# Two hybrid convolution, state-space and recurrent blocks with FFNs, 256 tokens

A Trainium2 kernel in Tile, and a series of changes to it. Each change is traced through the code, then its result is given.

`block_kernel` does not issue instructions directly: the `Engine` wrappers record each call into a `Recorder`, which derives dependencies from overlapping tile regions. `schedule` then lists the ops one at a time with a cost model, per-tag slot counts and priorities, and `run` issues them in that order under `tc.manual_schedule()`. Weight units stream by DMA into three `raw` buffers, ScalarE copies them into `hi`, VectorE subtracts to get `lo`, and TensorE forms three float32r products per matmul into PSUM. Most intermediate activations live in the `u` tiles, and the depthwise convolution works in `cv` and `pr` tiles at a priority set back by `LATER`. Tile generates the semaphores and gives each tile its slot at its first write.

## The inputs

The reference program's inputs, by name, type and shape:

~~~text
x: float32 [1, 256, 1024]
mix_pre_g: float32 [1, 1024]
w_in: float32 [1, 1024, 10272]
gate_b: float32 [1, 2048]
glu_b: float32 [1, 2048]
conv_dw_w: float32 [1, 31, 1024]
conv_dw_b: float32 [1, 1024]
conv_ln_g: float32 [1, 1024]
conv_ln_b: float32 [1, 1024]
conv_pw_w: float32 [1, 1024, 1024]
conv_pw_b: float32 [1, 1024]
ssm_conv_w: float32 [1, 4, 4096]
ssm_conv_b: float32 [1, 4096]
dt_bias: float32 [1, 32]
a_log: float32 [1, 32]
d_skip: float32 [1, 32]
ssm_norm_g: float32 [1, 2048]
ssm_out_w: float32 [1, 2048, 1024]
w_out: float32 [1, 1024, 1024]
mix_post_g: float32 [1, 1024]
ffn_pre_g: float32 [1, 1024]
w_gate_up: float32 [1, 1024, 5632]
w_down: float32 [1, 2816, 1024]
ffn_post_g: float32 [1, 1024]
norm1_g_2: float32 [1, 1024]
w_in_2: float32 [1, 1024, 3584]
lru_conv_w_2: float32 [1, 4, 1024]
lru_conv_b_2: float32 [1, 1024]
lru_wa_2: float32 [1, 16, 64, 64]
lru_ba_2: float32 [1, 1024]
lru_wx_2: float32 [1, 16, 64, 64]
lru_bx_2: float32 [1, 1024]
lru_lambda_2: float32 [1, 1024]
sc_conv_w_2: float32 [1, 3, 512]
w_out_2: float32 [1, 1536, 1024]
norm2_g_2: float32 [1, 1024]
w_up_2: float32 [1, 1024, 6144]
ffn_conv_w_2: float32 [1, 3, 6144]
w_down_2: float32 [1, 3072, 1024]
final_g_2: float32 [1024]
~~~

## The kernel

This version passes the check below.

~~~python
from collections import deque
from contextlib import ExitStack, contextmanager
from functools import partial
import concourse.bass as bass
import concourse.tile as tile
from concourse import mybir
from concourse._compat import with_exitstack
F32 = mybir.dt.float32
F32R = mybir.dt.float32r
BF16 = mybir.dt.bfloat16
AF = mybir.ActivationFunctionType
ALU = mybir.AluOpType
PSUM = bass.MemoryType.PSUM
P = 128
T = 256
DM = 1024
FH = 2816
DFF = 3072
RMS_EPS = 1e-6
LN_EPS = 1e-5
OFF_Z, OFF_XBC, OFF_DT, OFF_GATE = 2048, 4096, 8192, 8224
AHEAD = 1
UBUFS = 30
NPROD = 4
LATER = 200.0
RATE = 1.5
DELAY = 4
XLATE = 0.0
SOON = 20.0
TOL = 100.0
TABLE_US = 3.0
COLS = [
    ("mix_pre_g", 8), ("glu_b", 16), ("conv_dw_w", 31 * 8), ("conv_dw_b", 8),
    ("conv_ln_g", 8), ("conv_ln_b", 8), ("conv_pw_b", 8), ("ssm_conv_w", 4 * 32),
    ("ssm_conv_b", 32), ("gate_b", 16), ("d_skip", 16), ("ssm_norm_g", 16),
    ("dt_bias", 1), ("a_log", 1),
    ("lru_conv_w_2", 4 * 8), ("lru_conv_b_2", 8), ("lru_ba_2", 8), ("lru_bx_2", 8),
    ("lru_lambda_2", 8), ("sc_conv_w_2", 3 * 4), ("ffn_conv_w_2", 3 * 48),
]
COFF, _n = {}, 0
for _name, _w in COLS:
    COFF[_name] = _n
    _n += _w
NCOL = _n
K8 = [(0, 4), (4, 4)]
K12 = [(8, 4), (0, 4), (4, 4)]
K22 = [(0, 2)] + [(k, 4) for k in range(2, 22, 4)]
K24 = [(k, 4) for k in range(0, 24, 4)]
K_ID, K_LOW, K_MASK, K_E, K_SEL, K_N = 0, 128, 256, 384, 416, 432
def free_size(ap):
    n = 1
    for d in ap.shape[1:]:
        n *= d
    return n
def cost_ns(eng, method, args, kw):
    out = args[0]
    n = free_size(out)
    if eng == "pe":
        if method == "transpose":
            return 0.8333 * n
        lhs = args[1]
        if lhs.dtype == BF16:
            return 0.4167 * n
        if lhs.dtype == F32R:
            return (0.4167 if n >= 256 else 1.6667) * n
        return (1.6667 if free_size(lhs) > 64 else 0.9) * n
    if eng == "act":
        t = (51 if args[1].space == PSUM else 93) + 0.8333 * n
        t += 93 * sum(isinstance(kw.get(k), bass.AP) for k in ("bias", "scale"))
        return t + (92 if "accum_out" in kw else 0)
    if eng == "dve":
        if method == "scalar_tensor_tensor":
            return (129 if isinstance(args[2], bass.AP) else 67) + 1.042 * n
        if method == "tensor_scalar":
            return (129 if isinstance(args[2], bass.AP) else 67) + 0.52 * n
        if method in ("tensor_copy", "memset"):
            return 67 + 0.52 * n
        return 67 + (6.3 if method == "reciprocal" else 1.042) * n
    return 100 + 0.9 * n
class Op:
    __slots__ = ("i", "eng", "ns", "calls", "prio", "deps", "tiles", "func", "dma")
class Recorder:
    LATENCY = 130.0
    TABLES = {AF.Exp: 1, AF.Sigmoid: 2, AF.Silu: 3, AF.Gelu_apprx_tanh: 4, AF.Sqrt: 5}
    def __init__(self, nc):
        self.nc, self.ops, self.clock, self.offset, self.group = nc, [], 0.0, 0.0, None
        self.seen, self.open = {}, False
        self.tensors = {}
    def engine(self, key, eng):
        return Engine(self, key, eng)
    @contextmanager
    def shift(self, us):
        old, self.offset = self.offset, self.offset + us
        yield
        self.offset = old
    @contextmanager
    def block(self):
        self.open, self.group = True, None
        yield
        self.open, self.group = False, None
    def region(self, ap):
        t = ap.tensor
        row = 1
        for d in t.shape[1:]:
            row *= d
        if ap.space == PSUM:
            return (0, 128, 0, row)
        p, f = divmod(ap.offset, row)
        last = f + sum((n - 1) * s for s, n in ap.ap[1:])
        return (p, p + ap.ap[0][1], f, last + 1)
    def add(self, key, eng, method, args, kw):
        outs = [args[0]] + ([kw["accum_out"]] if "accum_out" in kw else [])
        ins = [x for x in (*args[1:], *(v for k, v in kw.items() if k != "accum_out")) if isinstance(x, bass.AP)]
        dma = method == "dma_start"
        ns = 60.0 if dma else cost_ns(key, method, args, kw)
        if self.open and self.group is not None:
            op = self.group
            op.ns += ns
        else:
            op = Op()
            op.i, op.eng, op.ns, op.calls, op.deps, op.tiles = len(self.ops), key, ns, [], set(), set()
            op.prio = self.clock + self.offset
            op.func = args[2] if key == "act" and not dma else None
            op.dma = 0
            self.ops.append(op)
            self.group = op
        if dma:
            op.dma = 4 * free_size(args[0]) * args[0].shape[0]
        op.calls.append((eng, method, args, kw))
        if key == "pe":
            self.clock += ns / 1000
        for aps, w in ((ins, False), (outs, True)):
            for ap in aps:
                t = ap.tensor
                if not hasattr(t, "tag_meta"):
                    continue
                self.tensors[t.name] = t
                op.tiles.add(t.name)
                r = self.region(ap)
                kept = []
                for o, q, ow in self.seen.setdefault(t.name, []):
                    hit = q[0] < r[1] and r[0] < q[1] and q[2] < r[3] and r[2] < q[3]
                    if hit and (w or ow) and o != op.i:
                        op.deps.add(o)
                    inside = r[0] <= q[0] and q[1] <= r[1] and r[2] <= q[2] and q[3] <= r[3]
                    if not (w and inside):
                        kept.append((o, q, ow))
                if (op.i, r, w) not in kept:
                    kept.append((op.i, r, w))
                self.seen[t.name] = kept
    def schedule(self):
        ops = self.ops
        succ, wait = [[] for _ in ops], [len(o.deps) for o in ops]
        for o in ops:
            for d in o.deps:
                succ[d].append(o.i)
        users, order, slots, where = {}, {}, {}, {}
        for o in ops:
            for t in sorted(o.tiles):
                if t not in users:
                    tag = self.tensors[t].tag
                    slots.setdefault(tag, [0.0] * self.tensors[t].tag_meta.bufs)
                    where[t] = tag
                    order.setdefault(tag, []).append(t)
                users[t] = users.get(t, 0) + 1
        ready, end, start = [0.0] * len(ops), [0.0] * len(ops), [0.0] * len(ops)
        placed, last_use = set(), {}
        free = {}
        able = {}
        for o in ops:
            able.setdefault(o.eng, set())
            free[o.eng] = 0.0
            if not wait[o.i]:
                able[o.eng].add(o.i)
        table, dma_free, left = 0, 0.0, len(ops)
        out = []
        def slot_time(new):
            s = 0.0
            for tag in {where[t] for t in new}:
                mine = [t for t in new if where[t] == tag]
                earlier = min(order[tag].index(t) for t in mine)
                if len(slots[tag]) < earlier + len(mine):
                    return None
                s = max(s, sorted(slots[tag])[len(mine) - 1])
            return s
        while left:
            best = None
            for e, ids in able.items():
                cand = []
                for i in ids:
                    o = ops[i]
                    s = max(free[e], ready[i])
                    if best is not None and s > best[0] + TOL:
                        continue
                    new = [t for t in o.tiles if t not in placed]
                    if new:
                        q = slot_time(new)
                        if q is None:
                            continue
                        s = max(s, q)
                    cand.append((s, i))
                if not cand:
                    continue
                m = min(cand)[0]
                pick = None
                for s, i in cand:
                    if s <= m + TOL:
                        o = ops[i]
                        p = o.prio
                        if e == "act" and o.func in self.TABLES and self.TABLES[o.func] != table:
                            p += TABLE_US
                        if pick is None or (p, i) < pick[:2]:
                            pick = (p, i, s)
                if best is None or pick[2] < best[0]:
                    best = (pick[2], pick[1], e)
            if best is None:
                raise RuntimeError("no instruction can be placed")
            s, i, e = best
            o = ops[i]
            ns = o.ns
            if e == "act":
                f = self.TABLES.get(o.func)
                if f is not None and f != table:
                    table, ns = f, ns + 1283
                elif o.func == AF.Tanh and table in (0, 5):
                    table, ns = 1, ns + 1283
            start[i], free[e] = s, s + ns
            end[i] = s + ns
            if o.dma:
                dma_free = max(dma_free, s + 1500) + o.dma / 360
                end[i] = dma_free + 500
            able[e].discard(i)
            for t in o.tiles - placed:
                placed.add(t)
                slots[where[t]].remove(min(slots[where[t]]))
                order[where[t]].remove(t)
            for t in o.tiles:
                users[t] -= 1
                last_use[t] = max(last_use.get(t, 0.0), end[i])
                if not users[t]:
                    slots[where[t]].append(last_use[t] + 50)
            for j in succ[i]:
                lat = 0.0 if ops[j].eng == e == "pe" else self.LATENCY
                ready[j] = max(ready[j], end[i] + lat)
                wait[j] -= 1
                if not wait[j]:
                    able[ops[j].eng].add(j)
            out.append(o)
            left -= 1
        self.span, self.start, self.end_of = max(end), start, end
        return out
    def issue(self, call):
        eng, method, args, kw = call
        return getattr(eng, method)(*args, **kw)
    def run(self, tc):
        with tc.manual_schedule():
            for o in self.schedule():
                for call in o.calls:
                    self.issue(call)
class Engine:
    def __init__(self, rec, key, eng):
        self.rec, self.key, self.eng = rec, key, eng
    def __getattr__(self, method):
        return partial(self.put, method)
    def put(self, method, *args, **kw):
        self.rec.add(self.key, self.eng, method, args, kw)
@with_exitstack
def block_kernel(ctx: ExitStack, tc: tile.TileContext, a: dict, out: bass.AP):
    nc = tc.nc
    rec = Recorder(nc)
    act, dve, pe = rec.engine("act", nc.scalar), rec.engine("dve", nc.vector), rec.engine("pe", nc.tensor)
    sync, pool = rec.engine("sp", nc.sync), rec.engine("pool", nc.gpsimd)
    cp = ctx.enter_context(tc.tile_pool(name="cp", bufs=1))
    wp = ctx.enter_context(tc.tile_pool(name="wp", bufs=3))
    hp = ctx.enter_context(tc.tile_pool(name="hp", bufs=4))
    bp = ctx.enter_context(tc.tile_pool(name="bp", bufs=7))
    tp = ctx.enter_context(tc.tile_pool(name="tp", bufs=9))
    sp = ctx.enter_context(tc.tile_pool(name="sp", bufs=16))
    cvp = ctx.enter_context(tc.tile_pool(name="cvp", bufs=4))
    prp = ctx.enter_context(tc.tile_pool(name="prp", bufs=2))
    up = ctx.enter_context(tc.tile_pool(name="up", bufs=UBUFS))
    pa = ctx.enter_context(tc.tile_pool(name="pa", bufs=4, space=PSUM))
    pm = ctx.enter_context(tc.tile_pool(name="pm", bufs=4, space=PSUM))
    cnt = [0]
    def nm(s):
        cnt[0] += 1
        return f"{s}{cnt[0]}"
    def u(dt=F32, shape=(P, 2, T)):
        return up.tile(list(shape), dt, tag="u", name=nm("u"))
    def big(dt=F32, shape=(P, DM)):
        return bp.tile(list(shape), dt, tag="b", name=nm("b"))
    def row(dt=F32, shape=(64, T)):
        return tp.tile(list(shape), dt, tag="t", name=nm("t"))
    def small(n):
        return sp.tile([P, n], F32, tag="s", name=nm("s"))
    def acc():
        return pa.tile([P, 2, T], F32, tag="acc", name=nm("acc"))
    def misc(shape=(P, 2, T), dt=F32):
        return pm.tile(list(shape), dt, tag="m", name=nm("m"))
    def flat(t):
        return t.rearrange("p a b -> p (a b)")
    units = []
    def cols_unit(w, k0, nk, c0):
        units.append((nk, [(slice(0, 512), w[k0 * P:(k0 + nk) * P, c0:c0 + 512])]))
    def pair_unit(w, k0, nk, c0, c1):
        units.append((nk, [
            (slice(0, 256), w[k0 * P:(k0 + nk) * P, c0:c0 + 256]),
            (slice(256, 512), w[k0 * P:(k0 + nk) * P, c1:c1 + 256]),
        ]))
    w_in, w_in_2 = a["w_in"], a["w_in_2"]
    for g in range(4):
        for k in (0, 4):
            pair_unit(w_in, k, 4, 256 * g, 1024 + 256 * g)
    def w_in_group(c):
        for k in (0, 4):
            cols_unit(w_in, k, 4, c)
    for g in range(4):
        w_in_group(OFF_XBC + 2048 + 512 * g)
    for g in range(4):
        w_in_group(OFF_Z + 512 * g)
        w_in_group(OFF_XBC + 512 * g)
    for g in range(4):
        w_in_group(OFF_GATE + 512 * g)
    for g in range(2):
        for k in (0, 4, 8, 12):
            cols_unit(a["ssm_out_w"], k, 4, 512 * g)
    for g in range(2):
        for k in (0, 4):
            cols_unit(a["conv_pw_w"], k, 4, 512 * g)
    for k in (0, 4):
        for c in range(2):
            cols_unit(a["w_out"], k, 4, 512 * c)
    for g in range(11):
        for k in (0, 4):
            pair_unit(a["w_gate_up"], k, 4, 256 * g, FH + 256 * g)
    for k, n in K22:
        for c in range(2):
            cols_unit(a["w_down"], k, n, 512 * c)
    for c in (1024, 0, 512, 2560, 3072, 2048, 1536):
        for k in (0, 4):
            cols_unit(w_in_2, k, 4, c)
    for k, n in K12:
        for c in range(2):
            cols_unit(a["w_out_2"], k, n, 512 * c)
    for g in range(12):
        for k in (0, 4):
            pair_unit(a["w_up_2"], k, 4, 256 * g, DFF + 256 * g)
    for k, n in K24:
        for c in range(2):
            cols_unit(a["w_down_2"], k, n, 512 * c)
    wt = {}
    issued, taken = [0], [0]
    def ahead(n):
        while issued[0] < min(n, len(units)):
            i = issued[0]
            nk, parts = units[i]
            raw = wp.tile([P, 4, 512], F32, tag="raw", name=f"raw{i}")
            hi = wp.tile([P, 4, 512], F32R, tag="hi", name=f"hi{i}")
            lo = wp.tile([P, 4, 512], F32R, tag="lo", name=f"lo{i}")
            for cs, src in parts:
                sync.dma_start(raw[:, :nk, cs], src.rearrange("(k p) c -> p k c", p=P))
            act.activation(hi[:, :nk], raw[:, :nk], AF.Copy)
            dve.tensor_tensor(lo[:, :nk], raw[:, :nk], hi[:, :nk].bitcast(F32), ALU.subtract)
            wt[i] = (hi, lo, nk)
            issued[0] += 1
    def take():
        i = taken[0]
        taken[0] += 1
        ahead(i + 1 + AHEAD)
        return wt.pop(i)
    steps, credit = deque(), [0.0]
    def hook():
        credit[0] += RATE
        while steps and credit[0] >= 1.0:
            steps.popleft()()
            credit[0] -= 1.0
        credit[0] = min(credit[0], RATE)
    def mm3(ps, lh, ll, rh, rl, start, stop):
        pe.matmul(ps, lh, rh, start=start, stop=False, skip_group_check=True)
        pe.matmul(ps, ll, rh, start=False, stop=False, skip_group_check=True)
        pe.matmul(ps, lh, rl, start=False, stop=stop, skip_group_check=True)
    def a_group(h, nu):
        ps = (acc(), acc())
        for i in range(nu):
            hi, lo, nk = take()
            last = i == nu - 1
            for c in range(4):
                cs = slice(c * P, (c + 1) * P)
                o = ps[c // 2][:, c % 2]
                with rec.block():
                    for k in range(nk):
                        hh, hl = h[4 * i + k]
                        s0 = i == 0 and k == 0 and c % 2 == 0
                        pe.matmul(o, hi[:, k, cs], hh, start=s0, stop=False, skip_group_check=True)
                        pe.matmul(o, hi[:, k, cs], hl, start=False, stop=False, skip_group_check=True)
                with rec.block():
                    for k in range(nk):
                        pe.matmul(o, lo[:, k, cs], h[4 * i + k][0], start=False, stop=last and k == nk - 1, skip_group_check=True)
                hook()
        return ps
    def b_part(o, w, h, k0, t, first, last):
        hi, lo, nk = w
        ts = slice(t * P, (t + 1) * P)
        with rec.block():
            for k in range(nk):
                hh, hl = h[k0 + k]
                pe.matmul(o, hh[:, ts], hi[:, k], start=first and k == 0, stop=False, skip_group_check=True)
                pe.matmul(o, hl[:, ts], hi[:, k], start=False, stop=False, skip_group_check=True)
        with rec.block():
            for k in range(nk):
                pe.matmul(o, h[k0 + k][0][:, ts], lo[:, k], start=False, stop=last and k == nk - 1, skip_group_check=True)
    def b_pair(h):
        w = [take(), take()]
        ps = [flat(acc()) for _ in range(2)]
        for t in range(2):
            for i in range(2):
                b_part(ps[t], w[i], h, 4 * i, t, i == 0, i == 1)
        return ps
    def b_all(h, k_units, done):
        ps = [[flat(acc()) for _ in range(2)] for _ in range(2)]
        for i, (k0, _) in enumerate(k_units[:-1]):
            for c in range(2):
                w = take()
                for t in range(2):
                    b_part(ps[t][c], w, h, k0, t, i == 0, False)
        w = [take(), take()]
        warm = small(1)
        act.activation(warm, w[0][0][:, 0, 0:1].bitcast(F32), AF.Sqrt, scale=0.0)
        for t in range(2):
            for c in range(2):
                b_part(ps[t][c], w[c], h, k_units[-1][0], t, False, True)
            done(t, ps[t])
    def split(src):
        hi, lo = u(F32R), u(F32R)
        act.activation(hi, src, AF.Copy)
        dve.tensor_tensor(lo, src, hi.bitcast(F32), ALU.subtract)
        return [(hi[:, i], lo[:, i]) for i in range(2)]
    def new_h():
        hi = [hp.tile([P, 4, T], F32R, tag="h", name=nm("h")) for _ in range(2)]
        lo = [hp.tile([P, 4, T], F32R, tag="h", name=nm("h")) for _ in range(2)]
        return hi, lo, [(hi[k // 4][:, k % 4], lo[k // 4][:, k % 4]) for k in range(8)]
    xt = [big(), big()]
    kc = cp.tile([P, K_N], F32, name="kc")
    pc = cp.tile([P, NCOL], F32, name="pc")
    for t in range(2):
        sync.dma_start(xt[t], a["x"][t * P:(t + 1) * P, :])
    act.dma_start(kc, a["consts"])
    act.dma_start(pc, a["cols"])
    def col(name, i, rows=P):
        return pc[:rows, COFF[name] + i:COFF[name] + i + 1]
    ident = kc[:, K_ID:K_ID + P]
    low = kc[:, K_LOW:K_LOW + P]
    ones = cp.tile([P, P], F32, name="ones")
    dve.memset(ones, 1.0)
    eps = cp.tile([P, 3], F32, name="eps")
    dve.memset(eps[:, 0:1], RMS_EPS)
    dve.memset(eps[:, 1:2], LN_EPS)
    dve.memset(eps[:, 2:3], 4.0 * RMS_EPS)
    idb = cp.tile([P, P], BF16, name="idb")
    mkb = cp.tile([P, 2, P], BF16, name="mkb")
    er = cp.tile([64, 32], F32R, name="er")
    def rstd_of(ss, n, scale, e=0):
        sd, rs = small(n), small(n)
        act.activation(sd, ss, AF.Sqrt, bias=eps[:, e:e + 1], scale=scale)
        dve.reciprocal(rs, sd)
        return rs
    def sum_sq(dst, src):
        junk = u(F32, (P, 512))
        act.activation(junk, src, AF.Square, accum_out=dst)
    def norm_col(parts, e=0):
        ss, s1 = small(2), small(1)
        for c in range(2):
            sum_sq(ss[:, c:c + 1], parts[c])
        dve.tensor_tensor(s1, ss[:, 0:1], ss[:, 1:2], ALU.add)
        return rstd_of(s1, 1, 1.0 / DM, e)
    def diag(rs):
        d = row(F32, (P, P))
        dve.tensor_scalar(d, ident, rs, None, ALU.mult)
        return d
    def put_t(src, hi, lo, c, t, dg=None):
        ps = misc((P, 4, P))
        ts = slice(t * P, (t + 1) * P)
        for k in range(4):
            x = src[:, k * P:(k + 1) * P]
            if dg is None:
                pe.transpose(ps[:, k], x, ident)
            else:
                pe.matmul(ps[:, k], x, dg, start=True, stop=True, skip_group_check=True)
        act.activation(hi[c][:, :, ts], ps, AF.Copy)
        dve.tensor_tensor(lo[c][:, :, ts], ps, hi[c][:, :, ts].bitcast(F32), ALU.subtract)
    def softplus(dst, v, mk):
        e, rc, z, z2, q, mx = mk(), mk(), mk(), mk(), mk(), mk()
        act.activation(e, v, AF.Abs)
        act.activation(e, e, AF.Exp, scale=-1.0)
        dve.tensor_scalar(rc, e, 2.0, None, ALU.add)
        dve.reciprocal(rc, rc)
        dve.tensor_tensor(z, e, rc, ALU.mult)
        dve.tensor_tensor(z2, z, z, ALU.mult)
        dve.tensor_scalar(q, z2, 1.0 / 15.0, None, ALU.mult)
        for c in (13.0, 11.0, 9.0, 7.0, 5.0, 3.0):
            dve.scalar_tensor_tensor(q, q, 1.0 / c, z2, ALU.add, ALU.mult)
        dve.scalar_tensor_tensor(q, q, 1.0, z, ALU.add, ALU.mult)
        dve.tensor_scalar(mx, v, 0.0, None, ALU.max)
        dve.scalar_tensor_tensor(dst, q, 2.0, mx, ALU.mult, ALU.add)
    def load_row(name):
        r = big()
        sync.dma_start(r, a[name].to_broadcast([P, DM]))
        return r
    ahead(AHEAD)
    hi, lo, h = new_h()
    ss = small(2)
    act.activation(big(), xt[0], AF.Square, accum_out=ss[:, 0:1])
    dve.scalar_tensor_tensor(big(), xt[1], 1.0, xt[1], ALU.mult, ALU.mult, accum_out=ss[:, 1:2])
    rs = rstd_of(ss, 2, 1.0 / DM)
    dg = [diag(rs[:, t:t + 1]) for t in range(2)]
    for c2 in range(4):
        ps = misc()
        for c in range(2):
            for t in range(2):
                pe.matmul(ps[:, c, t * P:(t + 1) * P], xt[t][:, (2 * c2 + c) * P:(2 * c2 + c + 1) * P], dg[t],
                          start=True, stop=True, skip_group_check=True)
        for c in range(2):
            k = 2 * c2 + c
            g = col("mix_pre_g", k)
            act.activation(h[k][0], ps[:, c], AF.Identity, scale=g)
            dve.scalar_tensor_tensor(h[k][1], ps[:, c], g, h[k][0].bitcast(F32), ALU.mult, ALU.subtract)
    dve.tensor_copy(idb, ident)
    for r in range(2):
        dve.tensor_copy(mkb[:, r], kc[:, K_MASK:K_MASK + P])
    act.activation(er, kc[:64, K_E:K_E + 32], AF.Copy)
    wd, wdh, wdl = big(F32, (P, 8, P)), big(F32R, (P, 8, P)), big(F32R, (P, 8, P))
    pool.memset(wd, 0.0)
    for r in range(2):
        sync.dma_start(wd[:, :, 32 * r:32 * r + 32], w_in[:, OFF_DT:OFF_DT + 32].rearrange("(k p) c -> p k c", p=P))
    act.activation(wdh, wd, AF.Copy)
    dve.tensor_tensor(wdl, wd, wdh.bitcast(F32), ALU.subtract)
    ps = misc()
    for k in range(8):
        mm3(ps[:, 0], wdh[:, k], wdl[:, k], h[k][0], h[k][1], k == 0, k == 7)
    dv, dt, adt, acs = row(), row(), row(), row()
    act.activation(dv, ps[:64, 0], AF.Identity, bias=col("dt_bias", 0, 64))
    softplus(dt, dv, row)
    an = small(1)
    act.activation(an[:64], col("a_log", 0, 64), AF.Exp)
    dve.tensor_scalar(adt, dt, an[:64], -1.0, ALU.mult, ALU.mult)
    for c in range(2):
        cs = slice(c * P, (c + 1) * P)
        dve.tensor_tensor_scan(acs[:, cs], ones[:64], adt[:, cs], 0.0, ALU.mult, ALU.add)
    ah = row(F32R)
    act.activation(ah, acs, AF.Copy)
    st = cp.tile([64, 3, P], F32R, name="st")
    for seg, c in ((0, 1), (1, 0), (2, 1)):
        cs = slice(c * P, (c + 1) * P)
        dve.tensor_copy(st[:32, seg], ah[:32, cs].bitcast(F32))
        dve.tensor_tensor(st[32:64, seg], acs[32:64, cs], ah[32:64, cs].bitcast(F32), ALU.subtract)
    ps = misc((P, 6, 32))
    for i, (src, c) in enumerate(((dt, 0), (dt, 1), (acs, 1), (acs, 0), (adt, 0))):
        pe.transpose(ps[:, i], src[:32, c * P:(c + 1) * P], ident[:32, :32])
    tok = cp.tile([P, 5, 32], F32, name="tok")
    dve.tensor_copy(tok, ps[:, :5])
    bias = cp.tile([P, 3, 32], F32, name="bias")
    dve.tensor_scalar(bias[:, 0:2], tok[:, 2:4], -1.0, None, ALU.mult)
    ps = misc((P, 1, 32))
    pe.matmul(ps[:, 0], low, tok[:, 4], start=True, stop=True)
    dve.tensor_copy(bias[:, 2], ps[:, 0])
    cv, v = [], []
    def tap(k, ct):
        y, x = cv[ct // 2][:, ct % 2], v[ct // 2][:, ct % 2]
        w = col("conv_dw_w", 31 * ct + k)
        if k == 30:
            act.activation(y, x, AF.Identity, scale=w, bias=col("conv_dw_b", ct))
        else:
            s = 30 - k
            dve.scalar_tensor_tensor(y[:, s:], x[:, :T - s], w, y[:, s:], ALU.mult, ALU.add)
    def tap2(k, i):
        s = 30 - k
        pr = prp.tile([P, 2, T], F32, tag="pr", name=nm("pr"))
        for c in range(2):
            act.activation(pr[:, c, s:], v[i][:, c, :T - s], AF.Copy, scale=col("conv_dw_w", 31 * (2 * i + c) + k))
        dve.tensor_tensor(cv[i][:, :, s:], cv[i][:, :, s:], pr[:, :, s:], ALU.add)
    def conv_taps(i):
        cv.append(cvp.tile([P, 2, T], F32, tag="cv", name=nm("cv")))
        for k in range(30, -1, -1):
            if k < 30 and (k * NPROD) // 30 != ((k + 1) * NPROD) // 30:
                tap2(k, i)
            else:
                tap(k, 2 * i)
                tap(k, 2 * i + 1)
    for g in range(4):
        pv, pg = a_group(h, 2)
        sg, vt = u(), u()
        for c in range(2):
            act.activation(sg[:, c], pg[:, c], AF.Sigmoid, bias=col("glu_b", 8 + 2 * g + c))
        for c in range(2):
            dve.scalar_tensor_tensor(vt[:, c], pv[:, c], col("glu_b", 2 * g + c), sg[:, c], ALU.add, ALU.mult)
        v.append(vt)
        with rec.shift(LATER):
            conv_taps(g)
    xbc = {}
    def xbc_group(g):
        for b, ps in enumerate(a_group(h, 2)):
            y = u()
            for c in range(2):
                ct = 4 * g + 2 * b + c
                w = [col("ssm_conv_w", 4 * ct + k) for k in range(4)]
                act.activation(y[:, c], ps[:, c], AF.Identity, scale=w[3], bias=col("ssm_conv_b", ct))
            for k in (2, 1, 0):
                for c in range(2):
                    s = 3 - k
                    dve.scalar_tensor_tensor(y[:, c, s:], ps[:, c, :T - s], col("ssm_conv_w", 4 * (4 * g + 2 * b + c) + k),
                                             y[:, c, s:], ALU.mult, ALU.add)
            o = u()
            with rec.shift(XLATE):
                act.activation(o, y, AF.Silu)
            xbc[2 * g + b] = o
    live = {}
    def ssd_prep(g):
        xs = xbc[g]
        bt, ct = xbc[8 + g // 2][:, g % 2], xbc[12 + g // 2][:, g % 2]
        pg = misc((P, 512))
        pe.matmul(pg[:, 0:128], bt[:, P:], ct[:, P:], start=True, stop=True, skip_group_check=True)
        pe.matmul(pg[:, 128:384], bt[:, :P], ct, start=True, stop=True, skip_group_check=True)
        gs = u(F32, (P, 512))
        act.activation(gs[:, :384], pg[:, :384], AF.Copy)
        px = misc()
        for c in range(2):
            for s in range(2):
                pe.transpose(px[:, s, c * P:(c + 1) * P], xs[:, c, s * P:(s + 1) * P], ident)
        xd = u()
        for s in range(2):
            for r in range(4):
                hs = slice(64 * r, 64 * r + 64)
                act.activation(xd[:, s, hs], px[:, s, hs], AF.Copy, scale=tok[:, s, 4 * g + r:4 * g + r + 1])
        live[g] = (gs, xd)
    def ssd_a(g, r):
        hd = 4 * g + r
        pd = misc((P, 512))
        pe.matmul(pd[:, :384], er[:, hd:hd + 1].to_broadcast([64, P]), flat(st), start=True, stop=False, skip_group_check=True)
        pe.matmul(pd[:, :256], idb, flat(mkb), start=False, stop=True, skip_group_check=True)
        d = u(F32, (P, 512))
        for i in range(3):
            ss = slice(i * P, (i + 1) * P)
            act.activation(d[:, ss], pd[:, ss], AF.Exp, bias=bias[:, i, hd:hd + 1])
        dve.tensor_tensor(d[:, :384], d[:, :384], live[g][0][:, :384], ALU.mult)
        live[g, r] = d
    def ssd_b(g, r):
        if r == 0:
            live[g, "y"] = misc()
        py, xd, m = live[g, "y"], live[g][1], live.pop((g, r))
        o = py[64 * (r % 2):64 * (r % 2) + 64, r // 2]
        hs = slice(64 * r, 64 * r + 64)
        pe.matmul(o, xd[:, 0, hs], m[:, 128:384], start=True, stop=False, skip_group_check=True)
        pe.matmul(o[:, P:], xd[:, 1, hs], m[:, 0:128], start=False, stop=True, skip_group_check=True)
    def ssd_end(g):
        xs, py = xbc[g], live.pop((g, "y"))
        live.pop(g)
        for c in range(2):
            dve.scalar_tensor_tensor(xs[:, c], xs[:, c], col("d_skip", 2 * g + c), py[:, c], ALU.mult, ALU.add)
        dve.tensor_tensor(xs, xs, zt[g], ALU.mult)
    def ssd_steps(g):
        a, b = [partial(ssd_a, g, r) for r in range(4)], [partial(ssd_b, g, r) for r in range(4)]
        return [partial(ssd_prep, g), a[0], a[1], b[0], a[2], b[1], a[3], b[2], b[3], partial(ssd_end, g)]
    hy = [None] * 16
    def ssd_norm(g0):
        ps = misc()
        for g in range(g0, g0 + 4):
            sq = u()
            act.activation(sq, xbc[g], AF.Square)
            for c in range(2):
                pe.matmul(ps[:4, 0], kc[:, K_SEL + 4 * (g - g0):K_SEL + 4 * (g - g0) + 4], sq[:, c],
                          start=g == g0 and c == 0, stop=g == g0 + 3 and c == 1)
        sd, rs = row(F32, (4, T)), row(F32, (4, T))
        act.activation(sd, ps[:4, 0], AF.Sqrt, bias=eps[:4, 0:1], scale=1.0 / 256)
        dve.reciprocal(rs, sd)
        live["rs", g0] = rs
    def ssd_scale(g):
        pb = misc()
        pe.matmul(pb[:, 0], ident[:4, g % 4:g % 4 + 1].to_broadcast([4, P]), live["rs", g // 4 * 4], start=True, stop=True)
        for c in range(2):
            dve.scalar_tensor_tensor(xbc[g][:, c], xbc[g][:, c], col("ssm_norm_g", 2 * g + c), pb[:, 0], ALU.mult, ALU.mult)
        hy[2 * g:2 * g + 2] = split(xbc[g])
    gt = []
    half_b = small(16)
    dve.tensor_scalar(half_b, pc[:, COFF["gate_b"]:COFF["gate_b"] + 16], 0.5, None, ALU.mult)
    def gate_group(g):
        for b, ps in enumerate(a_group(h, 2)):
            o = u()
            for c in range(2):
                act.activation(o[:, c], ps[:, c], AF.Tanh, scale=0.5, bias=half_b[:, 4 * g + 2 * b + c:4 * g + 2 * b + c + 1])
            if g < 2:
                act.activation(o, o, AF.Identity, bias=ones[:, 0:1])
            gt.append(o)
    zt = []
    def z_group(g):
        for ps in a_group(h, 2):
            z = u()
            act.activation(z, ps, AF.Silu)
            zt.append(z)
    for g in range(4, 8):
        xbc_group(g)
    for g in range(4):
        z_group(g)
        xbc_group(g)
        steps.extend([lambda: None] * DELAY + ssd_steps(2 * g) + ssd_steps(2 * g + 1))
        if g % 2 == 1:
            steps.append(partial(ssd_norm, 2 * g - 2))
            steps.extend(partial(ssd_scale, i) for i in range(2 * g - 2, 2 * g + 2))
    for g in range(4):
        gate_group(g)
    while steps:
        steps.popleft()()
    ps = misc()
    for ct in range(8):
        pe.matmul(ps[:, 0], ones, cv[ct // 2][:, ct % 2], start=ct == 0, stop=ct == 7)
    mu = row(F32, (P, T))
    act.activation(mu, ps[:, 0], AF.Copy, scale=1.0 / DM)
    ps = misc()
    for i in range(4):
        dve.tensor_tensor(cv[i], cv[i], mu.unsqueeze(1).to_broadcast([P, 2, T]), ALU.subtract)
        sq = u()
        act.activation(sq, cv[i], AF.Square)
        for c in range(2):
            pe.matmul(ps[:, 0], ones, sq[:, c], start=i == 0 and c == 0, stop=i == 3 and c == 1)
    sd, rs = row(F32, (P, T)), row(F32, (P, T))
    act.activation(sd, ps[:, 0], AF.Sqrt, bias=eps[:, 1:2], scale=1.0 / DM)
    dve.reciprocal(rs, sd)
    hc = []
    for i in range(4):
        dve.tensor_tensor(cv[i], cv[i], rs.unsqueeze(1).to_broadcast([P, 2, T]), ALU.mult)
        for c in range(2):
            act.activation(cv[i][:, c], cv[i][:, c], AF.Silu, scale=col("conv_ln_g", 2 * i + c), bias=col("conv_ln_b", 2 * i + c))
        hc.extend(split(cv[i]))
    for g in range(2):
        for b, ps in enumerate(a_group(hy, 4)):
            o = gt[4 + 2 * g + b]
            dve.scalar_tensor_tensor(o, o, 1.0, ps, ALU.add, ALU.mult)
    hm = []
    for g in range(2):
        for b, ps in enumerate(a_group(hc, 2)):
            i = 2 * g + b
            o = gt[i]
            for c in range(2):
                dve.scalar_tensor_tensor(o[:, c], ps[:, c], col("conv_pw_b", 2 * i + c), o[:, c], ALU.add, ALU.mult)
            dve.tensor_tensor(o, o, gt[4 + i], ALU.add)
            hm.extend(split(o))
    def load_rows(*names):
        return [load_row(n) for n in names]
    def mixed_in(post, pre, x, e=0):
        pg, g = load_rows(post, pre)
        xg = [big(), big()]
        for t in range(2):
            dve.tensor_tensor(xg[t], x[t], g, ALU.mult)
        dve.tensor_tensor(g, pg, g, ALU.mult)
        hi, lo, h = new_h()
        rn = [None, None]
        def done(t, ps):
            with rec.shift(-SOON):
                rs = norm_col(ps, e)
                for c in range(2):
                    cs = slice(512 * c, 512 * c + 512)
                    y = u(F32, (P, 512))
                    dve.scalar_tensor_tensor(y, ps[c], rs, g[:, cs], ALU.mult, ALU.mult)
                    dve.tensor_tensor(xg[t][:, cs], xg[t][:, cs], y, ALU.add)
                    put_t(xg[t][:, cs], hi, lo, c, t)
            for c in range(2):
                cs = slice(512 * c, 512 * c + 512)
                y = u(F32, (P, 512))
                dve.scalar_tensor_tensor(y, ps[c], rs, pg[:, cs], ALU.mult, ALU.mult)
                dve.tensor_tensor(x[t][:, cs], x[t][:, cs], y, ALU.add)
            rn[t] = norm_col([x[t][:, :512], x[t][:, 512:]])
        return done, h, rn
    done, h, rn = mixed_in("mix_post_g", "ffn_pre_g", xt, 2)
    b_all(hm, K8, done)
    f = []
    for g in range(11):
        ps = b_pair(h)
        sg = u()
        for t in range(2):
            act.activation(sg[:, t], ps[t][:, :T], AF.Silu, scale=rn[t])
            dve.scalar_tensor_tensor(sg[:, t], ps[t][:, T:], rn[t], sg[:, t], ALU.mult, ALU.mult)
        pf = misc()
        for c in range(2):
            for t in range(2):
                pe.transpose(pf[:, c, t * P:(t + 1) * P], sg[:, t, c * P:(c + 1) * P], ident)
        f.extend(split(pf))
    c8, lam = small(8), small(8)
    dve.tensor_scalar(lam, pc[:, COFF["lru_lambda_2"]:COFF["lru_lambda_2"] + 8], -1.0, None, ALU.mult)
    softplus(c8, lam, lambda: small(8))
    dve.tensor_scalar(c8, c8, -8.0, None, ALU.mult)
    done, h, rn = mixed_in("ffn_post_g", "norm1_g_2", xt)
    b_all(f, K22, done)
    bd = []
    for w in range(2):
        for i in range(2):
            t_ = u(F32, (P, 4, P))
            sync.dma_start(t_, a["lru_w"][w, 4 * i:4 * i + 4].rearrange("k p c -> p k c"))
            bd.append(t_)
    def gate_half():
        ps = b_pair(h)
        o = [u(F32, (P, 512)) for _ in range(2)]
        for t in range(2):
            act.activation(o[t], ps[t], AF.Gelu_apprx_tanh, scale=rn[t])
        return o
    gg = [gate_half()]
    rb = row(F32, (P, T))
    ps = misc()
    for t in range(2):
        pe.matmul(ps[:, 0, t * P:(t + 1) * P], ones, diag(rn[t]), start=True, stop=True, skip_group_check=True)
    dve.tensor_copy(rb, ps[:, 0])
    rb2 = row(F32, (P, T))
    dve.tensor_tensor(rb2, rb, rb, ALU.mult)
    def both(r):
        return r.unsqueeze(1).to_broadcast([P, 2, T])
    xl = []
    for g in range(2):
        for b, ps in enumerate(a_group(h, 2)):
            z, y = u(), u()
            dve.tensor_tensor(z, ps, both(rb), ALU.mult)
            for c in range(2):
                ct = 4 * g + 2 * b + c
                act.activation(y[:, c], z[:, c], AF.Identity, scale=col("lru_conv_w_2", 4 * ct + 3), bias=col("lru_conv_b_2", ct))
            for k in (2, 1, 0):
                for c in range(2):
                    s = 3 - k
                    dve.scalar_tensor_tensor(y[:, c, s:], z[:, c, :T - s], col("lru_conv_w_2", 4 * (4 * g + 2 * b + c) + k),
                                             y[:, c, s:], ALU.mult, ALU.add)
            xl.append(y)
    la, ea, hx = [None] * 4, [None] * 4, []
    def lru_gates(i):
        pr, pi = misc(), misc()
        for c in range(2):
            ct = 2 * i + c
            pe.matmul(pr[:, c], bd[ct // 4][:, ct % 4], xl[i][:, c], start=True, stop=True, skip_group_check=True)
            pe.matmul(pi[:, c], bd[2 + ct // 4][:, ct % 4], xl[i][:, c], start=True, stop=True, skip_group_check=True)
        r, ig = u(), u()
        for c in range(2):
            act.activation(r[:, c], pr[:, c], AF.Sigmoid, bias=col("lru_ba_2", 2 * i + c))
            act.activation(ig[:, c], pi[:, c], AF.Sigmoid, bias=col("lru_bx_2", 2 * i + c))
        dve.tensor_tensor(xl[i], xl[i], ig, ALU.mult)
        dve.tensor_tensor(r, r, c8[:, 2 * i:2 * i + 2].unsqueeze(2).to_broadcast([P, 2, T]), ALU.mult)
        la[i] = r
    def lru_decay(i):
        e, a2 = u(), u()
        act.activation(e, la[i], AF.Exp)
        act.activation(la[i], la[i], AF.Tanh)
        act.activation(a2, e, AF.Square)
        dve.scalar_tensor_tensor(la[i], a2, 1.0, la[i], ALU.add, ALU.mult)
        ea[i] = e
    def lru_input(i):
        act.activation(la[i], la[i], AF.Sqrt, scale=-1.0)
        dve.tensor_tensor(xl[i], xl[i], la[i], ALU.mult)
        for c in range(2):
            dve.tensor_tensor_scan(la[i][:, c], ea[i][:, c], xl[i][:, c], 0.0, ALU.mult, ALU.add)
    def lru_out(i):
        pg = misc()
        for c in range(2):
            k = (2 * i + c) % 4
            for t in range(2):
                pe.transpose(pg[:, c, t * P:(t + 1) * P], gg[i // 2][t][:, k * P:(k + 1) * P], ident)
        dve.tensor_tensor(la[i], la[i], pg, ALU.mult)
        hx.extend(split(la[i]))
    for i in range(4):
        steps.append(partial(lru_gates, i))
    for i in range(4):
        steps.append(partial(lru_decay, i))
    for i in range(4):
        steps.append(partial(lru_input, i))
    cc = []
    for ps in a_group(h, 2):
        o = u()
        dve.tensor_tensor(o, ps, both(rb2), ALU.mult)
        cc.append(o)
    cy = []
    for b, ps in enumerate(a_group(h, 2)):
        dve.tensor_tensor(cc[b], ps, cc[b], ALU.mult)
        y = u()
        for c in range(2):
            ct = 2 * b + c
            act.activation(y[:, c], cc[b][:, c], AF.Identity, scale=col("sc_conv_w_2", 3 * ct + 2))
            for k in (1, 0):
                s = 2 - k
                dve.scalar_tensor_tensor(y[:, c, s:], cc[b][:, c, :T - s], col("sc_conv_w_2", 3 * ct + k), y[:, c, s:], ALU.mult, ALU.add)
        cy.append(y)
    hs = []
    for b, ps in enumerate(a_group(h, 2)):
        dve.tensor_tensor(cy[b], ps, cy[b], ALU.mult)
        dve.tensor_tensor(cy[b], cy[b], both(rb), ALU.mult)
        hs.extend(split(cy[b]))
    gg.append(gate_half())
    while steps:
        steps.popleft()()
    for i in range(4):
        lru_out(i)
    hx = hx + hs
    hi, lo, h = new_h()
    gr, = load_rows("norm2_g_2")
    def done2(t, ps):
        with rec.shift(-SOON):
            xg = big()
            for c in range(2):
                cs = slice(512 * c, 512 * c + 512)
                dve.tensor_tensor(xt[t][:, cs], ps[c], xt[t][:, cs], ALU.add)
            rs = norm_col([xt[t][:, :512], xt[t][:, 512:]])
            for c in range(2):
                cs = slice(512 * c, 512 * c + 512)
                dve.tensor_tensor(xg[:, cs], xt[t][:, cs], gr[:, cs], ALU.mult)
            d = diag(rs)
            for c in range(2):
                put_t(xg[:, 512 * c:512 * c + 512], hi, lo, c, t, d)
    b_all(hx, K12, done2)
    f = []
    for g in range(12):
        if g == 0:
            ps, pt = b_pair(h), [misc(), misc()]
            for t in range(2):
                y = u(F32, (P, 512))
                act.activation(y, ps[t], AF.Copy)
                for b in range(2):
                    for c in range(2):
                        pe.transpose(pt[b][:, c, t * P:(t + 1) * P], y[:, (2 * b + c) * P:(2 * b + c + 1) * P], ident)
            ps = pt
        else:
            ps = a_group(h, 2)
        ys = []
        for b in range(2):
            y = u()
            for c in range(2):
                act.activation(y[:, c], ps[b][:, c], AF.Identity, scale=col("ffn_conv_w_2", 3 * (24 * b + 2 * g + c) + 2))
            for k in (1, 0):
                for c in range(2):
                    s = 2 - k
                    dve.scalar_tensor_tensor(y[:, c, s:], ps[b][:, c, :T - s], col("ffn_conv_w_2", 3 * (24 * b + 2 * g + c) + k),
                                             y[:, c, s:], ALU.mult, ALU.add)
            ys.append(y)
        act.activation(ys[0], ys[0], AF.Gelu_apprx_tanh)
        dve.tensor_tensor(ys[0], ys[0], ys[1], ALU.mult)
        f.extend(split(ys[0]))
    gr, = load_rows("final_g_2")
    def done3(t, ps):
        y = big()
        with rec.shift(-SOON):
            for c in range(2):
                cs = slice(512 * c, 512 * c + 512)
                dve.tensor_tensor(xt[t][:, cs], ps[c], xt[t][:, cs], ALU.add)
            rs = norm_col([xt[t][:, :512], xt[t][:, 512:]])
            for c in range(2):
                cs = slice(512 * c, 512 * c + 512)
                dve.tensor_tensor(y[:, cs], xt[t][:, cs], gr[:, cs], ALU.mult)
            act.activation(y[:, :512], y[:, :512], AF.Copy, scale=rs)
            act.dma_start(out[t * P:(t + 1) * P, :512], y[:, :512])
            dve.tensor_scalar(y[:, 512:], y[:, 512:], rs, None, ALU.mult)
            sync.dma_start(out[t * P:(t + 1) * P, 512:], y[:, 512:])
    b_all(f, K24, done3)
    rec.run(tc)
_BIG = ["w_in", "conv_pw_w", "ssm_out_w", "w_out", "w_gate_up", "w_down", "w_in_2", "w_out_2", "w_up_2", "w_down_2"]
_ROWS = ["mix_post_g", "ffn_pre_g", "ffn_post_g", "norm1_g_2", "norm2_g_2", "final_g_2"]
_TAPS = {"conv_dw_w": 31, "ssm_conv_w": 4, "lru_conv_w_2": 4, "sc_conv_w_2": 3, "ffn_conv_w_2": 3}
def kernel(**inputs):
    import numpy as _np
    import concourse.bacc as _bacc
    import concourse.tile as _tile
    from concourse import mybir as _mybir
    from concourse.bass_utils import run_bass_kernel_spmd as _run
    ins = {k: _np.asarray(v) for k, v in inputs.items()}
    arrays = {"x": ins["x"].reshape(T, DM)}
    for n in _BIG:
        arrays[n] = ins[n][0]
    for n in _ROWS:
        arrays[n] = ins[n].reshape(1, DM)
    cols = _np.zeros((P, NCOL), _np.float32)
    for n, w in COLS:
        v = ins[n].reshape(ins[n].shape[1:])
        o = COFF[n]
        if n in _TAPS:
            k = _TAPS[n]
            cols[:, o:o + w] = v.reshape(k, w // k, P).transpose(2, 1, 0).reshape(P, w)
        elif n in ("dt_bias", "a_log"):
            cols[:32, o] = v
            cols[32:64, o] = v
        elif n == "d_skip":
            cols[:, o:o + w] = _np.repeat(v, 64).reshape(w, P).T
        else:
            cols[:, o:o + w] = v.reshape(w, P).T
    arrays["cols"] = cols
    lru = _np.zeros((2, 8, P, P), _np.float32)
    for i, n in enumerate(("lru_wa_2", "lru_wx_2")):
        w = ins[n][0]
        for b in range(8):
            lru[i, b, :64, :64] = w[2 * b]
            lru[i, b, 64:, 64:] = w[2 * b + 1]
    arrays["lru_w"] = lru
    i = _np.arange(P)
    k = _np.zeros((P, K_N), _np.float32)
    k[:, K_ID:K_ID + P] = i[:, None] == i[None, :]
    k[:, K_LOW:K_LOW + P] = i[:, None] > i[None, :]
    k[:, K_MASK:K_MASK + P] = _np.where(i[:, None] > i[None, :], -1e30, 0.0)
    k[:, K_E:K_E + 32] = (i[:, None] % 32) == _np.arange(32)[None, :]
    for g in range(4):
        k[:, K_SEL + 5 * g] = 1.0
    arrays["consts"] = k
    nc = _bacc.Bacc("TRN2", target_bir_lowering=False, num_devices=1)
    aps, feed = {}, {}
    for n, v in arrays.items():
        v = _np.ascontiguousarray(v)
        feed[f"in_{n}"] = v
        aps[n] = nc.dram_tensor(f"in_{n}", v.shape, _mybir.dt.from_np(v.dtype), kind="ExternalInput").ap()
    o = nc.dram_tensor("out_0", (T, DM), F32, kind="ExternalOutput").ap()
    with _tile.TileContext(nc) as tc:
        block_kernel(tc, aps, o)
    r = _run(nc, [feed], core_ids=[0])
    return r.results[0]["out_0"].reshape(1, T, DM)
~~~

## The check

Each version is built for the chip and then run in the instruction-level simulator with its race detector on. The run must end, and the outputs must be finite and agree with the reference within bounds. A version can fail by a data race (a PSUM bank conflict among them), a semaphore race, a deadlock, NaN or inf, wrong values, a read of memory that it has not written, or a refusal by the build. The simulator fills memory that was never written with NaN and refuses most reads of bytes that still belong to an earlier tile. Tile gives a tile its slot at its first write; tiles of one tag take their slots in the order in which the code first writes them, while other ready work may be reordered; a deadlock over slots is found when the kernel is built.

## Change 1, to the kernel above

This one passes the check and is taken as given; some later changes start from it.

~~~diff
--- before.py
+++ after.py
@@ -20,9 +20,9 @@
 LN_EPS = 1e-5
 OFF_Z, OFF_XBC, OFF_DT, OFF_GATE = 2048, 4096, 8192, 8224
 AHEAD = 1
-UBUFS = 30
+UBUFS = 36
 NPROD = 4
-LATER = 200.0
+LATER = 100.0
 RATE = 1.5
 DELAY = 4
 XLATE = 0.0
@@ -78,7 +78,7 @@
         return 67 + (6.3 if method == "reciprocal" else 1.042) * n
     return 100 + 0.9 * n
 class Op:
-    __slots__ = ("i", "eng", "ns", "calls", "prio", "deps", "tiles", "func", "dma")
+    __slots__ = ("i", "eng", "ns", "calls", "prio", "deps", "tiles", "func", "dma", "new")
 class Recorder:
     LATENCY = 130.0
     TABLES = {AF.Exp: 1, AF.Sigmoid: 2, AF.Silu: 3, AF.Gelu_apprx_tanh: 4, AF.Sqrt: 5}
@@ -156,12 +156,14 @@
                 succ[d].append(o.i)
         users, order, slots, where = {}, {}, {}, {}
         for o in ops:
+            o.new = []
             for t in sorted(o.tiles):
                 if t not in users:
                     tag = self.tensors[t].tag
                     slots.setdefault(tag, [0.0] * self.tensors[t].tag_meta.bufs)
                     where[t] = tag
                     order.setdefault(tag, []).append(t)
+                    o.new.append(t)
                 users[t] = users.get(t, 0) + 1
         ready, end, start = [0.0] * len(ops), [0.0] * len(ops), [0.0] * len(ops)
         placed, last_use = set(), {}
@@ -174,11 +176,11 @@
                 able[o.eng].add(o.i)
         table, dma_free, left = 0, 0.0, len(ops)
         out = []
-        def slot_time(new):
+        def slot_time(o):
             s = 0.0
-            for tag in {where[t] for t in new}:
-                mine = [t for t in new if where[t] == tag]
-                earlier = min(order[tag].index(t) for t in mine)
+            for tag in {where[t] for t in o.new}:
+                mine = [t for t in o.new if where[t] == tag]
+                earlier = order[tag].index(mine[0])
                 if len(slots[tag]) < earlier + len(mine):
                     return None
                 s = max(s, sorted(slots[tag])[len(mine) - 1])
@@ -192,9 +194,8 @@
                     s = max(free[e], ready[i])
                     if best is not None and s > best[0] + TOL:
                         continue
-                    new = [t for t in o.tiles if t not in placed]
-                    if new:
-                        q = slot_time(new)
+                    if o.new:
+                        q = slot_time(o)
                         if q is None:
                             continue
                         s = max(s, q)
@@ -230,10 +231,10 @@
                 dma_free = max(dma_free, s + 1500) + o.dma / 360
                 end[i] = dma_free + 500
             able[e].discard(i)
-            for t in o.tiles - placed:
-                placed.add(t)
-                slots[where[t]].remove(min(slots[where[t]]))
-                order[where[t]].remove(t)
+            for t in o.new:
+                tag = where[t]
+                slots[tag].remove(min(slots[tag]))
+                order[tag].remove(t)
             for t in o.tiles:
                 users[t] -= 1
                 last_use[t] = max(last_use.get(t, 0.0), end[i])
@@ -247,7 +248,7 @@
                     able[ops[j].eng].add(j)
             out.append(o)
             left -= 1
-        self.span, self.start, self.end_of = max(end), start, end
+        self.span = max(end)
         return out
     def issue(self, call):
         eng, method, args, kw = call
@@ -276,8 +277,6 @@
     bp = ctx.enter_context(tc.tile_pool(name="bp", bufs=7))
     tp = ctx.enter_context(tc.tile_pool(name="tp", bufs=9))
     sp = ctx.enter_context(tc.tile_pool(name="sp", bufs=16))
-    cvp = ctx.enter_context(tc.tile_pool(name="cvp", bufs=4))
-    prp = ctx.enter_context(tc.tile_pool(name="prp", bufs=2))
     up = ctx.enter_context(tc.tile_pool(name="up", bufs=UBUFS))
     pa = ctx.enter_context(tc.tile_pool(name="pa", bufs=4, space=PSUM))
     pm = ctx.enter_context(tc.tile_pool(name="pm", bufs=4, space=PSUM))
@@ -574,12 +573,12 @@
             dve.scalar_tensor_tensor(y[:, s:], x[:, :T - s], w, y[:, s:], ALU.mult, ALU.add)
     def tap2(k, i):
         s = 30 - k
-        pr = prp.tile([P, 2, T], F32, tag="pr", name=nm("pr"))
+        pr = u()
         for c in range(2):
             act.activation(pr[:, c, s:], v[i][:, c, :T - s], AF.Copy, scale=col("conv_dw_w", 31 * (2 * i + c) + k))
         dve.tensor_tensor(cv[i][:, :, s:], cv[i][:, :, s:], pr[:, :, s:], ALU.add)
     def conv_taps(i):
-        cv.append(cvp.tile([P, 2, T], F32, tag="cv", name=nm("cv")))
+        cv.append(u())
         for k in range(30, -1, -1):
             if k < 30 and (k * NPROD) // 30 != ((k + 1) * NPROD) // 30:
                 tap2(k, i)
~~~

## Change 2, to the kernel above

~~~diff
--- before.py
+++ after.py
@@ -22,7 +22,7 @@
 AHEAD = 1
 UBUFS = 30
 NPROD = 4
-LATER = 200.0
+LATER = 100.0
 RATE = 1.5
 DELAY = 4
 XLATE = 0.0
@@ -247,7 +247,7 @@
                     able[ops[j].eng].add(j)
             out.append(o)
             left -= 1
-        self.span, self.start, self.end_of = max(end), start, end
+        self.span = max(end)
         return out
     def issue(self, call):
         eng, method, args, kw = call
@@ -574,12 +574,12 @@
             dve.scalar_tensor_tensor(y[:, s:], x[:, :T - s], w, y[:, s:], ALU.mult, ALU.add)
     def tap2(k, i):
         s = 30 - k
-        pr = prp.tile([P, 2, T], F32, tag="pr", name=nm("pr"))
+        pr = up.tile([P, 2, T], F32, tag="pr", bufs=2, name=nm("pr"))
         for c in range(2):
             act.activation(pr[:, c, s:], v[i][:, c, :T - s], AF.Copy, scale=col("conv_dw_w", 31 * (2 * i + c) + k))
         dve.tensor_tensor(cv[i][:, :, s:], cv[i][:, :, s:], pr[:, :, s:], ALU.add)
     def conv_taps(i):
-        cv.append(cvp.tile([P, 2, T], F32, tag="cv", name=nm("cv")))
+        cv.append(up.tile([P, 2, T], F32, tag="cv", bufs=4, name=nm("cv")))
         for k in range(30, -1, -1):
             if k < 30 and (k * NPROD) // 30 != ((k + 1) * NPROD) // 30:
                 tap2(k, i)
~~~

The change allocates `pr` and `cv` from the `up` pool under their own tags with `bufs=2` and `bufs=4`, lowers `LATER` to 100, and stops storing `start` and `end_of`. Two things are to be checked: whether `tag_meta.bufs` gives `schedule` the per-tag counts that Tile uses, and whether the earlier conv taps still leave an order in which every `u`, `cv` and `pr` tile gets a slot.

`slots.setdefault(tag, [0.0] * self.tensors[t].tag_meta.bufs)` reads the count from the metadata of the tile's own tag and keys the list by tag. `pr` gets two entries, `cv` four and `u` keeps 30, which are the counts in the two `tile` calls and in `UBUFS`.

`LATER` enters only `op.prio`; dependencies and slot tests do not use it. `new = [t for t in o.tiles if t not in placed]` is worked out for every candidate, so either half-write of a `pr` tile is refused while no slot is free. A slot returns only when `users[t]` reaches zero. Every wait in the issued list therefore points to an earlier op, and no circle can form.

Something can always be placed. Four `cv` tiles have four slots, and each `pr` is read right after its two writes are recorded. `u` is tightest at `hc`: 16 `hy`, 8 `gt` and 8 `hc` make 32. The last split waits, while `a_group(hy, 4)` needs no new `u` tile and frees 16. `start` and `end_of` have no reader.

Verdict: it passes the check.

Result: the version passed the check.

## Change 3, on top of change 2

~~~diff
--- before.py
+++ after.py
@@ -574,12 +574,12 @@
             dve.scalar_tensor_tensor(y[:, s:], x[:, :T - s], w, y[:, s:], ALU.mult, ALU.add)
     def tap2(k, i):
         s = 30 - k
-        pr = up.tile([P, 2, T], F32, tag="pr", bufs=2, name=nm("pr"))
+        pr = prp.tile([P, 2, T], F32, tag="pr", name=nm("pr"))
         for c in range(2):
             act.activation(pr[:, c, s:], v[i][:, c, :T - s], AF.Copy, scale=col("conv_dw_w", 31 * (2 * i + c) + k))
         dve.tensor_tensor(cv[i][:, :, s:], cv[i][:, :, s:], pr[:, :, s:], ALU.add)
     def conv_taps(i):
-        cv.append(up.tile([P, 2, T], F32, tag="cv", bufs=4, name=nm("cv")))
+        cv.append(cvp.tile([P, 2, T], F32, tag="cv", name=nm("cv")))
         for k in range(30, -1, -1):
             if k < 30 and (k * NPROD) // 30 != ((k + 1) * NPROD) // 30:
                 tap2(k, i)
~~~

The change moves the `pr` and `cv` tiles from per-tag slots in `up` back to the separate pools `prp` and `cvp`. Two things are to be checked: whether `prp` and `cvp` are still opened with the two and four slots that `schedule` reads from `tag_meta.bufs`, and whether each `pr` slot is reused only after the `tensor_tensor` add in `tap2` has read it.

The lines `cvp = ctx.enter_context(tc.tile_pool(name="cvp", bufs=4))` and `prp = ctx.enter_context(tc.tile_pool(name="prp", bufs=2))` stand untouched before `up`. The `tile` calls name no count of their own, so the tags `cv` and `pr` take four and two from their pools, and `schedule` builds lists of that length. `conv_taps` makes four `cv` tiles in all, so none of them waits for a slot.

Each `pr` tile has three users: two ScalarE writes, `pr[:, c, s:]` for c = 0 and 1, and the VectorE `tensor_tensor`. The add's read region spans both halves, so `op.deps` holds both writes and the add is placed after them. `users[t]` falls from 3 to 0 only with that add, and only then is the slot appended to `slots["pr"]`.

A next tile is tested through `placed` whichever half is tried first, so both halves are refused while two earlier tiles hold the slots. The 16 `pr` tiles pass through two slots, and each waits only for an add already in the issued list.

Verdict: it passes the check.

Result: the version passed the check.

## Change 4, on top of change 1

~~~diff
--- before.py
+++ after.py
@@ -20,7 +20,7 @@
 LN_EPS = 1e-5
 OFF_Z, OFF_XBC, OFF_DT, OFF_GATE = 2048, 4096, 8192, 8224
 AHEAD = 1
-UBUFS = 36
+UBUFS = 30
 NPROD = 4
 LATER = 100.0
 RATE = 1.5
@@ -573,12 +573,12 @@
             dve.scalar_tensor_tensor(y[:, s:], x[:, :T - s], w, y[:, s:], ALU.mult, ALU.add)
     def tap2(k, i):
         s = 30 - k
-        pr = u()
+        pr = up.tile([P, 2, T], F32, tag="pr", bufs=2, name=nm("pr"))
         for c in range(2):
             act.activation(pr[:, c, s:], v[i][:, c, :T - s], AF.Copy, scale=col("conv_dw_w", 31 * (2 * i + c) + k))
         dve.tensor_tensor(cv[i][:, :, s:], cv[i][:, :, s:], pr[:, :, s:], ALU.add)
     def conv_taps(i):
-        cv.append(u())
+        cv.append(up.tile([P, 2, T], F32, tag="cv", bufs=4, name=nm("cv")))
         for k in range(30, -1, -1):
             if k < 30 and (k * NPROD) // 30 != ((k + 1) * NPROD) // 30:
                 tap2(k, i)
~~~

The change gives `pr` and `cv` their own tags inside `up`, with two and four slots, and returns `UBUFS` to 30, keeping the precomputed `o.new` lists. Two things are to be checked: whether `tag_meta.bufs` reports those per-tag counts to `schedule`, and whether no op writing another part of a tile can be placed before the op that holds it in `o.new`.

`bufs=2` and `bufs=4` belong to the tags `pr` and `cv`, and `tag_meta.bufs` is read per tag, so `schedule` starts with two and four slots. The counts are right.

`tap2` runs at k = 29, 22, 14 and 7. Its two ScalarE writes, `pr[:, 0, s:]` and `pr[:, 1, s:]`, cover disjoint regions and have no mutual dependency; only the first lists the tile in `o.new`. With 29 and 22 holding both slots, the first halves for 14 and 7 are refused, but their second halves pass unchecked, at about 0.4 us each. VectorE has twelve taps, 4.7 us, between the adds for 29 and 22.

The k = 14 half takes the slot that add 29 frees. The k = 7 half then finds 22 and 14 holding both. Tile 22 needs its VectorE add, queued behind a `lo` subtraction: `LATER` sets the add back 100 us but not those, which come every 5.1 us of matmul time. That subtraction needs a `hi` copy queued behind the k = 7 half. Under `tc.manual_schedule()` both engines keep the listed order, so neither moves, and the three `raw` slots stay full.

Verdict: it deadlocks.

Result: the version deadlocked.

~~~text
DeadlockException: Deadlock detected!
Tile pr44_144 (needed by I-1563, InstActivation from kernel.py::255) is waiting for a slot of tag 'pr' of pool 'up' (bufs=2); all of that tag's slots are held by pr42_142, pr43_143.
Tile raw9_193 (needed by I-1624, InstDMACopy from kernel.py::255) is waiting for a slot of tag 'raw' of pool 'wp' (bufs=3); all of that tag's slots are held by raw6_165, raw7_177, raw8_180.
If the tiles on a line above must be live at the same time, raise bufs= for their tag or give some of them another tag.
  line 1007, in kernel: with _tile.TileContext(nc) as tc:
~~~

## Change 5, on top of change 1

~~~diff
--- before.py
+++ after.py
@@ -20,7 +20,7 @@
 LN_EPS = 1e-5
 OFF_Z, OFF_XBC, OFF_DT, OFF_GATE = 2048, 4096, 8192, 8224
 AHEAD = 1
-UBUFS = 36
+UBUFS = 30
 NPROD = 4
 LATER = 100.0
 RATE = 1.5
@@ -277,6 +277,8 @@
     bp = ctx.enter_context(tc.tile_pool(name="bp", bufs=7))
     tp = ctx.enter_context(tc.tile_pool(name="tp", bufs=9))
     sp = ctx.enter_context(tc.tile_pool(name="sp", bufs=16))
+    cvp = ctx.enter_context(tc.tile_pool(name="cvp", bufs=4))
+    prp = ctx.enter_context(tc.tile_pool(name="prp", bufs=2))
     up = ctx.enter_context(tc.tile_pool(name="up", bufs=UBUFS))
     pa = ctx.enter_context(tc.tile_pool(name="pa", bufs=4, space=PSUM))
     pm = ctx.enter_context(tc.tile_pool(name="pm", bufs=4, space=PSUM))
@@ -573,12 +575,12 @@
             dve.scalar_tensor_tensor(y[:, s:], x[:, :T - s], w, y[:, s:], ALU.mult, ALU.add)
     def tap2(k, i):
         s = 30 - k
-        pr = u()
+        pr = prp.tile([P, 2, T], F32, tag="pr", name=nm("pr"))
         for c in range(2):
             act.activation(pr[:, c, s:], v[i][:, c, :T - s], AF.Copy, scale=col("conv_dw_w", 31 * (2 * i + c) + k))
         dve.tensor_tensor(cv[i][:, :, s:], cv[i][:, :, s:], pr[:, :, s:], ALU.add)
     def conv_taps(i):
-        cv.append(u())
+        cv.append(cvp.tile([P, 2, T], F32, tag="cv", name=nm("cv")))
         for k in range(30, -1, -1):
             if k < 30 and (k * NPROD) // 30 != ((k + 1) * NPROD) // 30:
                 tap2(k, i)
~~~

The change restores the pools `cvp` and `prp` for the `cv` and `pr` tiles and returns `UBUFS` to 30, keeping the precomputed `o.new` lists. Two things are to be checked: whether ops writing disjoint halves of one tile, as for `sg[:, c]`, all wait for the slot reserved through `o.new`, and whether 30 `u` slots suffice with `LATER` at 100.

`sg[:, 0]` and `sg[:, 1]` are disjoint regions, so `add` puts no dependency between their writers, and only the first lists the tile in `o.new`. `slot_time(o)` is called only `if o.new`, so `schedule` never makes a second half wait for a slot. The same holds for `pr[:, 0, s:]` and `pr[:, 1, s:]`.

The GLU groups draw only `sg` and `vt` from `u`, eight tiles of 30, so `u` is not short there. `prp` has two slots, and `tap2` makes tiles at k = 29, 22, 14 and 7. Once 29 and 22 hold both, the second halves for 14 and 7 are still placed on ScalarE, ahead of the add for 22, which follows 4.7 us of VectorE taps.

The half for 14 takes the slot freed by add 29; the half for 7 stops, with 22 and 14 holding both. Add 22 stands on VectorE behind a `lo` subtraction, which `LATER` does not set back as it does the add. That subtraction needs a `hi` copy, which stands on ScalarE behind the stopped half. The circle closes, the three `raw` tiles are never drained, and weight loading stops too.

Verdict: it deadlocks.

Result: the version deadlocked.

~~~text
DeadlockException: Deadlock detected!
Tile pr44_150 (needed by I-1569, InstActivation from kernel.py::255) is waiting for a slot of tag 'pr' of pool 'prp' (bufs=2); all of that tag's slots are held by pr42_148, pr43_149.
Tile raw9_199 (needed by I-1630, InstDMACopy from kernel.py::255) is waiting for a slot of tag 'raw' of pool 'wp' (bufs=3); all of that tag's slots are held by raw6_171, raw7_183, raw8_186.
If the tiles on a line above must be live at the same time, raise bufs= for their tag or give some of them another tag.
  line 1009, in kernel: with _tile.TileContext(nc) as tc:
~~~
